# A change to a kernel

A Trainium2 kernel in Tile. Each change is traced through the code before it is run; then its result is given, and at the end why.

## The inputs

From the reference program:

~~~python
D_MODEL = 1024
BATCH = 1
SEQ = 512
DEPTH = 1
PLE_DIM = 256
MLA_HEADS = 8
MLA_NOPE_DIM = 64
MLA_ROPE_DIM = 32
MLA_V_DIM = 64
Q_LORA_RANK = 384
KV_LORA_RANK = 256
SB_HEADS = 8
SB_HEAD_DIM = 64
MLA_WIDTH = MLA_HEADS * MLA_V_DIM
SB_WIDTH = SB_HEADS * SB_HEAD_DIM
MIX_WIDTH = MLA_WIDTH + SB_WIDTH
IN_SPLITS = (Q_LORA_RANK,
             Q_LORA_RANK + KV_LORA_RANK,
             Q_LORA_RANK + KV_LORA_RANK + MLA_ROPE_DIM,
             Q_LORA_RANK + KV_LORA_RANK + MLA_ROPE_DIM + SB_WIDTH,
             Q_LORA_RANK + KV_LORA_RANK + MLA_ROPE_DIM + 2 * SB_WIDTH)
IN_COLS = Q_LORA_RANK + KV_LORA_RANK + MLA_ROPE_DIM + 3 * SB_WIDTH
ROPE_THETA = 10000.0
Q_BLOCK = 128
N_EXPERTS = 32
TOP_K = 4
D_FF = 1024
SWIGLU_LIMIT = 7.0
SWIGLU_ALPHA = 1.702
EXPERT_BLOCK = 128
RMS_EPS = 1e-6
MAX_POS_OFFSET = 4096
kernel_name = "hybrid_mla_stickbreak_moe_ple"
_drawn_inputs = setup_inputs
def setup_inputs(seed: int = 0) -> dict:
    key = jax.random.key(seed)
    ks = jax.random.split(key, 24)
    def nrm(k, shape, scale):
        return jax.random.normal(k, shape, jnp.float32) * scale
    def gain(k, shape):
        return 1.0 + 0.05 * jax.random.normal(k, shape, jnp.float32)
    offsets = jax.random.randint(ks[2], (BATCH, 1), 0, MAX_POS_OFFSET, dtype=jnp.int32)
    positions = offsets + jnp.arange(SEQ, dtype=jnp.int32)[None, :]
    return {
        'x': nrm(ks[0], (BATCH, SEQ, D_MODEL), 1.0),
        'p': nrm(ks[1], (DEPTH, BATCH, SEQ, PLE_DIM), 1.0),
        'positions': positions,
        'w_in': nrm(ks[3], (DEPTH, D_MODEL, IN_COLS), D_MODEL ** -0.5),
        'g_attn': gain(ks[4], (DEPTH, D_MODEL)),
        'g_cq': gain(ks[5], (DEPTH, Q_LORA_RANK)),
        'w_uq': nrm(ks[6], (DEPTH, Q_LORA_RANK, MLA_HEADS * (MLA_NOPE_DIM + MLA_ROPE_DIM)), Q_LORA_RANK ** -0.5),
        'g_ckv': gain(ks[7], (DEPTH, KV_LORA_RANK)),
        'w_ukv': nrm(ks[8], (DEPTH, KV_LORA_RANK, MLA_HEADS * (MLA_NOPE_DIM + MLA_V_DIM)), KV_LORA_RANK ** -0.5),
        'g_out_mla': gain(ks[9], (DEPTH, MLA_WIDTH)),
        'g_out_sb': gain(ks[10], (DEPTH, SB_WIDTH)),
        'w_o': nrm(ks[11], (DEPTH, MIX_WIDTH, D_MODEL), MIX_WIDTH ** -0.5),
        'g_moe': gain(ks[12], (DEPTH, D_MODEL)),
        'w_router': nrm(ks[13], (DEPTH, D_MODEL, N_EXPERTS), D_MODEL ** -0.5),
        'b_router': nrm(ks[14], (DEPTH, N_EXPERTS), 0.01),
        'w_gu': nrm(ks[15], (DEPTH, N_EXPERTS, D_MODEL, 2 * D_FF), D_MODEL ** -0.5),
        'b_gu': nrm(ks[16], (DEPTH, N_EXPERTS, 2 * D_FF), 0.01),
        'w_dn': nrm(ks[17], (DEPTH, N_EXPERTS, D_FF, D_MODEL), D_FF ** -0.5),
        'b_dn': nrm(ks[18], (DEPTH, N_EXPERTS, D_MODEL), 0.01),
        'g_ple': gain(ks[19], (DEPTH, D_MODEL)),
        'w_ple_gate': nrm(ks[20], (DEPTH, D_MODEL, D_MODEL), D_MODEL ** -0.5),
        'w_ple_proj': nrm(ks[21], (DEPTH, PLE_DIM, D_MODEL), PLE_DIM ** -0.5),
        'g_final': gain(ks[22], (D_MODEL,)),
    }
def setup_inputs(seed=0):
    import zlib
    import numpy as np
    out = dict(_drawn_inputs(seed))
    spreads = {}
    factors = {'b_router': 2.859, 'b_gu': 8.0, 'b_dn': 8.0, 'g_ple': 8.0}
    for name, (base, spread) in spreads.items():
        noise = np.random.default_rng([zlib.crc32(name.encode()), seed]).standard_normal(out[name].shape)
        drawn = base * np.exp(spread * noise) if base else spread * noise
        out[name] = __import__('jax').numpy.asarray(drawn.astype(out[name].dtype))
    for name, factor in factors.items():
        out[name] = (out[name] * factor).astype(out[name].dtype)
    return out
~~~

## The kernel

This version passes the check below. Parts that the changes do not touch are left out, as marked.

~~~python
import math
from contextlib import ExitStack
import concourse.bass as bass
import concourse.tile as tile
from concourse import mybir
from concourse.bass import ds
from concourse._compat import with_exitstack
F32 = mybir.dt.float32
F16 = mybir.dt.float16
BF16 = mybir.dt.bfloat16
I32 = mybir.dt.int32
U32 = mybir.dt.uint32
# ... lines 13 to 16 left out
P = 128
D = 1024
SEQ = 512
NT = SEQ // P
KD = D // P
NE = 32
# ... lines 23 to 28 left out
CAPS = [128, 128] + [128] * 4 + [112] * 2 + [96] * 4 + [80] * 6 + [72] * 2 + [64] * 12
MAXBLK = 48
SHIFT = 1200
RUNS = [0, 1]
for _i in range(15):
    RUNS += [2 + _i, 31 - _i]
@with_exitstack
def hybrid_layer(ctx: ExitStack, tc: tile.TileContext, x, p, positions, w_in, g_attn, g_cq, w_uq, g_ckv,
                 w_ukv, g_out_mla, g_out_sb, w_o, g_moe, w_router, b_router, w_gu, b_gu, w_dn, b_dn,
                 g_ple, w_ple_gate, w_ple_proj, g_final, out):
    nc = tc.nc
    V, A, G, PE, SY = nc.vector, nc.scalar, nc.gpsimd, nc.tensor, nc.sync
    def bc(ap, n):
        return ap.to_broadcast(n)
    x, out = x[0], out[0]
    p = p[0, 0]
    w_in, w_uq, w_ukv, w_o = w_in[0], w_uq[0], w_ukv[0], w_o[0]
    w_gu, b_gu, w_dn, b_dn = w_gu[0], b_gu[0], w_dn[0], b_dn[0]
    cst = ctx.enter_context(tc.tile_pool(name="cst", bufs=1))
# ... lines 48 to 53 stand in the diff
    T16 = 6
    ap_ = att.enter_context(tc.tile_pool(name="att", bufs=1, reuse_waits="tile"))
    po = att.enter_context(tc.tile_pool(name="po", bufs=2, space=PSUM, reuse_waits="tile"))
    pz = att.enter_context(tc.tile_pool(name="pz", bufs=2, space=PSUM, reuse_waits="tile"))
    pm = att.enter_context(tc.tile_pool(name="pm", bufs=2, space=PSUM, reuse_waits="tile"))
    def tmp32():
        return ap_.tile([P, 512], F32, name="t32", tag="t32", bufs=6)
    def load(name, ap, kk, n, eng=None, pool=None):
        r = (pool or rawp).tile([P, 4096], F32, name="raw", tag="raw")
        v = r[:, :kk * n].rearrange("p (k n) -> p k n", k=kk)
        if ap is not None:
            (eng or SY).dma_start(v, ap)
        return v
    def split_pieces(v, n):
        t = hlp.tile([P, 2, 4096], F16, name="whl", tag="raw")
        hv, lv = (t[:, q].rearrange("p (k n) -> p k n", k=v.shape[1]) for q in range(2))
        w = v.shape[2] // n
# ... lines 71 to 75 left out
    def split(v, scales=None, pool=None):
        kk, n = v.shape[1], v.shape[2]
        t = (pool or hlp).tile([P, 2, 4096], F16, name="whl", tag="raw")
        hv, lv = (t[:, q, :kk * n].rearrange("p (k n) -> p k n", k=kk) for q in range(2))
        if scales is None:
            for k in range(0, kk, -(-kk // 2)):
                q = slice(k, min(kk, k + -(-kk // 2)))
                A.activation(hv[:, q], v[:, q], AF.Copy, scale=SW)
                V.scalar_tensor_tensor(lv[:, q], v[:, q], SW, hv[:, q], op0=OP.mult, op1=OP.subtract)
        else:
            for k in range(kk):
                A.activation(hv[:, k], v[:, k], AF.Copy, scale=scales[:, k:k + 1])
                V.scalar_tensor_tensor(lv[:, k], v[:, k], scales[:, k:k + 1], hv[:, k], op0=OP.mult,
                                       op1=OP.subtract)
        return hv, lv
    def kview(ap):
        return ap.rearrange("(k p) f -> p k f", p=P)
    acc = cst.tile([P, NT, D], F32, name="acc")
    xv = x.rearrange("(i p) d -> p i d", p=P)
    for i in range(NT):
        SY.dma_start(acc[:, i], xv[:, i])
    wiv = kview(w_in)
    r_qs = load("qs", None, KD, 512)
    for m in range(4):
        SY.dma_start(r_qs[:, :, m * P:(m + 1) * P], wiv[:, :, 672 + m * P:672 + (m + 1) * P])
    posi = ap_.tile([NT, 2 * P], I32, name="posi", tag="t16h", bufs=T16)[:, :P]
    A.dma_start(posi, positions[0].rearrange("(i p) -> i p", p=P))
    t_ = tmp32()
    rows, jp, posr = t_[:48, :P], t_[:, P:2 * P], t_[:NT, 2 * P:3 * P]
    r0 = 0
    gcol = {}
    for name, g in (("attn", g_attn), ("cq", g_cq), ("ckv", g_ckv), ("om", g_out_mla), ("os", g_out_sb),
                    ("moe", g_moe), ("ple", g_ple)):
# ... lines 109 to 117 left out
    identb = ap_.tile([P, P], BF16, name="identb")
    V.tensor_copy(identb, identf)
    cmask = ap_.tile([P, P], BF16, name="cmask")
    V.tensor_scalar(cmask, jp, 0.0, NEG, op0=OP.is_gt, op1=OP.mult)
    smask = ap_.tile([P, P], BF16, name="smask")
    V.tensor_scalar(smask, jp, 0.0, NEG, op0=OP.is_le, op1=OP.mult)
    ntri = ap_.tile([P, P], F16, name="ntri")
# ... lines 125 to 129 left out
    before = cst.tile([P, P], F16, name="before")
    V.tensor_scalar(before, jp, 0.0, None, op0=OP.is_gt)
    slots = cst.tile([P, P], F16, name="slots")
    G.iota(slots, pattern=[[1, P]], base=-SHIFT, channel_multiplier=0, allow_small_or_imprecise_dtypes=True)
# ... lines 134 to 139 left out
    freq = ap_.tile([P, 16], F32, name="freq")
# ... lines 141 to 144 left out
    def rstd_of(ss, n, mul=1.0, name="rs"):
        w = ss.shape[1]
        r = small.tile([P, w], F32, name=name, bufs=4)
# ... lines 148 to 175 left out
    post = small.tile([P, NT], F32, name="post")
    V.tensor_copy(post, pps[:, :NT])
    t_ = tmp32()
    ang, nrd = (t_[:, q * 64:(q + 1) * 64].rearrange("p (i f) -> p i f", i=NT) for q in range(2))
# ... lines 180 to 190 left out
    sin_t = ap_.tile([P, NT, 16], F32, name="sin_t")
    A.activation(sin_t, ang, AF.Sin)
    V.scalar_tensor_tensor(ang, ang, -1.0, ang, op0=OP.mult, op1=OP.max)
    V.tensor_scalar(ang, ang, -1.0, math.pi / 2, op0=OP.mult, op1=OP.add)
    cos_t = ap_.tile([P, NT, 16], F32, name="cos_t")
    sin_i = A.activation(cos_t, ang, AF.Sin)
    junk = cst.tile([P, D], BF16, name="junk")
    epsc = cst.tile([P, 1], F32, name="epsc")
    V.memset(epsc, EPS)
    xs2 = [s8p.tile([P, 2, D], F32, name="xs", tag="s8") for _ in range(2)]
    xs = [xs2[i // 2][:, i % 2] for i in range(NT)]
    for i in range(NT):
        ss = small.tile([P, 1], F32, name="ss", bufs=4)
        A.activation(junk, acc[:, i], AF.Square, accum_out=ss)
        sq_ = A.activation(ss, ss, AF.Sqrt, scale=1.0 / D, bias=epsc)
        r = small.tile([P, 1], F32, name="rx", bufs=4)
        V.reciprocal(r, ss)
        V.tensor_scalar(xs[i], acc[:, i], r, None, op0=OP.mult)
    pl_ = A.preload_act_table_set("natural_log_exp_and_others")
# ... lines 210 to 217 stand in the diff
            PE.transpose(ps[:, i * P:(i + 1) * P], xs[i][:, k * P:(k + 1) * P], identf)
        hl(uTh[:, k], uTl[:, k], ps, gc("attn")[:, k:k + 1])
    sqh = s8p.tile([P, 8, SEQ], F16, name="sqh", tag="s8")
    sql = s8p.tile([P, 8, SEQ], F16, name="sql", tag="s8")
    def sb_unit(w, off, m, scale):
        ps = mmp()
        for k in range(KD):
            mm3(ps, w[0][:, k, m * P:(m + 1) * P], w[1][:, k, m * P:(m + 1) * P], uTh[:, k], uTl[:, k],
                k == 0, k == KD - 1)
        hl(sqh[:, off + m], sql[:, off + m], ps, scale / S)
    def tok_proj(ps, ah, al, w, c0, c1):
        kk = w[0].shape[1]
        for k in range(kk):
# ... lines 231 to 252 stand in the diff
        V.tensor_scalar(cs[:, :n], cs[:, :n], r, None, op0=OP.mult)
        if nr:
            V.tensor_scalar(kr[:, i], ps[:, n:n + nr], 1.0 / S, None, op0=OP.mult)
            rope(kr[:, i:i + 1], i, 1)
        def rest():
            tp = ptp()
            for k in range(n // P):
                PE.transpose(tp[:, k * P:(k + 1) * P], cs[:, k * P:(k + 1) * P], identf)
            hl(tk(th, i), tk(tl, i), tp[:, :n].rearrange("p (k t) -> p k t", t=P), SX)
        return rest
# ... lines 263 to 269 stand in the diff
        V.tensor_tensor(t2, x1, sb, op=OP.mult)
        V.tensor_tensor(x1, x1, cb, op=OP.mult)
        V.tensor_tensor(x2, x2, cb, op=OP.mult)
        V.tensor_tensor(x1, x1, t1, op=OP.subtract)
        V.tensor_tensor(x2, x2, t2, op=OP.add)
    wrt = ap_.tile([P, KD, NE], F32, name="wrt")
    SY.dma_start(wrt, kview(w_router[0]))
    brt = ap_.tile([P, NE], F32, name="brt")
    SY.dma_start(brt, b_router.to_broadcast([P, NE]))
    rmoe = ap_.tile([P, NT], F32, name="rmoe")
    M16 = rm.tile([P, NT, NE], F16, name="M16")
# ... lines 281 to 287 stand in the diff
    st256 = rm.tile([64, 2], F16, name="st256")
    def router_w():
        V.tensor_scalar(erow, slotf[:96, :NE].rearrange("p (o e) -> p o e", o=1).to_broadcast([96, 3, NE]), -1.0, 31.0,
                        op0=OP.mult, op1=OP.add)
        V.tensor_scalar(erow[:, :, 0:1], erow[:, :, 0:1], 200000.0, None, op0=OP.add)
        V.tensor_scalar(erow[:, :, 1:2], erow[:, :, 1:2], 100000.0, None, op0=OP.add)
        t96 = tmp32()[:96, :96]
        V.tensor_tensor(t96, erow.rearrange("p a e -> p (a e)"), identf[:96, :96], op=OP.mult)
        V.tensor_reduce(ecol, t96, axis=AX.X, op=OP.add)
        V.memset(permbd, 0.0)
        V.tensor_tensor(st256, identf[:64, 0:2], identf[:64, 32:34], op=OP.add)
        V.tensor_scalar(st256, st256, SW, None, op0=OP.mult)
        V.tensor_tensor(wrt, wrt, gc("moe").rearrange("p (k o) -> p k o", o=1).to_broadcast([P, KD, NE]), op=OP.mult)
        V.tensor_scalar(brt, brt, SX, None, op0=OP.mult)
    def bias_l():
        later["bgr"] = load("bgu", None, 1, 2 * D)[:, 0]
        for q in range(2):
            SY.dma_start(later["bgr"][q * 32:(q + 1) * 32], b_gu)
    def bias_w():
        b = later["bgr"]
        for c in range(0, 2 * D, 512):
            t = ap_.tile([P, 512], F16, name="bth", tag="t16h", bufs=T16)[32:64]
            A.activation(btab[0:32, c:c + 512], b[0:32, c:c + 512], AF.Copy, scale=SX)
            A.activation(t, b[32:64, c:c + 512], AF.Copy, scale=SX)
            V.scalar_tensor_tensor(btab[32:64, c:c + 512], b[32:64, c:c + 512], SX, t, op0=OP.mult, op1=OP.subtract)
    wq = {}
    vmh = ap_.tile([P, NT, 512], F16, name="vmh")
    vml = ap_.tile([P, NT, 512], F16, name="vml")
    kT = {}
    def head_transposes(t, th, tl):
        for g in range(2):
            ps = ptp()
            for h in range(4):
                PE.transpose(ps[:96, h * P:(h + 1) * P], t[:, g * 4 + h], identf)
            hl(th[:, g * 4:(g + 1) * 4], tl[:, g * 4:(g + 1) * 4],
# ... lines 323 to 330 stand in the diff
            ps = mmp()
            tok_proj(ps, tk(ckh, i), tk(ckl, i), wq["kv"], hg * 512, (hg + 1) * 512)
            v = ps.rearrange("p (h c) -> p h c", h=4)
            A.activation(t[:, hg * 4:(hg + 1) * 4, :64], v[:, :, :64], AF.Copy, scale=1.0 / S)
            vh = vmh[:, i, hg * 256:(hg + 1) * 256].rearrange("p (h c) -> p h c", h=4)
# ... lines 336 to 342 stand in the diff
            ps = mmp()
            tok_proj(ps[:, :384], tk(cqh, i), tk(cql, i), wq["q"], hg * 384, (hg + 1) * 384)
            A.activation(t[:, hg * 4:(hg + 1) * 4], ps[:, :384].rearrange("p (h c) -> p h c", h=4), AF.Copy,
                         scale=1.0 / S)
        rope(t[:, :, 64:], i, 8)
        later["q", i] = lambda: head_transposes(t, tk(qT[0][:96], i), tk(qT[1][:96], i))
    def tmp16():
        return (ap_.tile([P, 512], F16, name="t16h", tag="t16h", bufs=T16),
                ap_.tile([P, 512], F16, name="t16l", tag="t16l", bufs=T16))
    def sb_stages(i, hs, o):
        w = len(hs) * (i + 1) * P
        q_ = slice(i * P, (i + 1) * P)
        st = {}
        def blk(t, n, j):
            c = (n * (i + 1) + j) * P
            return t[:, c:c + P]
# ... lines 359 to 381 left out
        def sums():
            for n in range(len(hs)):
                for j in range(i + 1):
                    for jj in range(j, i + 1):
                        for s_ in st["s"]:
                            PE.matmul(blk(st["z"], n, j), ntri if jj == j else nones, blk(s_, n, jj), start=False,
# ... lines 388 to 395 left out
        def pv():
            ah, al = st["a"]
            for n, h in enumerate(hs):
                for j in range(i + 1):
                    mm3(o()[:, h], blk(ah, n, j), blk(al, n, j), vsh[:, j, h * 64:(h + 1) * 64],
                        vsl[:, j, h * 64:(h + 1) * 64], j == 0, j == i)
        return scores, soft, sums, probs, pv
    mla_scale = 96 ** -0.5
    def mla_stages(i, hs, o, rsum):
# ... lines 405 to 407 left out
        def scores():
            qh, ql = (tk(t_, i) for t_ in qT)
            ps = pz.tile([P, 512], F32, name="s", tag="s")
            for m, h in enumerate(hs):
                r = ps[:, m * n:(m + 1) * n]
                mm3(r, qh[:96, h], ql[:96, h], kT[0][:96, h, :n], kT[1][:96, h, :n], True, False)
                PE.matmul(r[:, n - P:], identb, cmask, start=False, stop=True, skip_group_check=True)
            st["s"] = ps
        def soft():
            ps = st["s"]
            mx = small.tile([P, 4], F32, name="mx", bufs=4)
# ... lines 419 to 429 left out
        def parts():
# ... lines 431 to 439 left out
        return scores, soft, transposes, parts, pv
# ... lines 441 to 446 left out
    dense = []
    def fill(ns):
        while dense and ns > 0:
            c, f = dense.pop(0)
# ... lines 451 to 457 left out
    def rsum_of(i):
        if i not in rs_t:
            rs_t[i] = small.tile([P, 8], F32, name="rsum", bufs=3)
        return rs_t[i]
    def group_out(i, g):
        ps = acco.pop((i, g))
        o = ap_.tile([P, 512], F32, name="o", tag="qkt", bufs=2)
        if g == 0:
            rsum = rs_t.pop(i)
            rr = small.tile([P, 8], F32, name="rr")
            V.tensor_scalar(rsum, rsum, 1024.0 * SX, None, op0=OP.mult)
            V.reciprocal(rr, rsum)
            V.tensor_tensor(o.rearrange("p (h d) -> p h d", h=8), ps,
                            rr.rearrange("p (h o) -> p h o", o=1).to_broadcast([P, 8, 64]), op=OP.mult)
        else:
            A.activation(o, ps.rearrange("p h d -> p (h d)"), AF.Copy, scale=1.0 / (1024.0 * SX))
        ss = small.tile([P, 1], F32, name="sso", bufs=4)
# ... lines 475 to 477 left out
        def rest():
            if i not in mT:
                mT[i] = (ap_.tile([P, KD, P], F16, name="mTh", tag="m2", bufs=2),
                         ap_.tile([P, KD, P], F16, name="mTl", tag="m2", bufs=2))
# ... lines 482 to 492 left out
    def route_a(i):
        ss = small.tile([P, 1], F32, name="ssm", bufs=4)
        A.activation(junk, acc[:, i], AF.Square, accum_out=ss)
        G.tensor_scalar(rmoe[:, i:i + 1], ss, 1.0 / D, EPS, op0=OP.mult, op1=OP.add)
        G.tensor_tensor(rmoe[:, i:i + 1], rmoe[:, i:i + 1], mhalf[:, :1], op=OP.pow)
        hT = []
        for q in range(2):
# ... lines 500 to 502 left out
            t = tmp32()
            if q:
                V.tensor_copy(t, tp)
            else:
                A.activation(t, tp, AF.Copy)
            hT.append(t)
        later["h", i] = hT
    def route_b(i):
        hT = later.pop(("h", i))
        ps = mmp()
        for k in range(KD):
            PE.matmul(ps[:, :NE], hT[k // 4][:, (k % 4) * P:(k % 4 + 1) * P], wrt[:, k], start=k == 0, stop=k == KD - 1)
        lg = small.tile([P, NE], F32, name="lg")
        V.scalar_tensor_tensor(lg, ps[:, :NE], rmoe[:, i:i + 1], brt, op0=OP.mult, op1=OP.add)
        t8 = small.tile([P, 8], F32, name="t8v")
        i8 = small.tile([P, 8], U32, name="i8v")
        V.max(t8, lg)
# ... lines 520 to 526 stand in the diff
            V.tensor_reduce(M16[:, i], eq.rearrange("p k e -> p e k"), axis=AX.X, op=OP.add)
        for ii in range(NT - 1, i - 1, -1):
            PE.matmul(ps[:, NE:2 * NE], before if ii == i else onesm, M16[:, ii], start=ii == NT - 1, stop=ii == i)
        V.scalar_tensor_tensor(posf[:, i], M16[:, i], -float(SHIFT), ps[:, NE:2 * NE], op0=OP.mult, op1=OP.add)
        def gates():
            nmx = small.tile([P, 1], F32, name="nmx")
            V.tensor_scalar(nmx, t8[:, 0:1], -1.0 / SX, None, op0=OP.mult)
            ex = small.tile([P, NE], F32, name="ex")
            A.activation(ex, lg, AF.Exp, scale=1.0 / SX, bias=nmx)
            V.tensor_tensor(ex, ex, M16[:, i], op=OP.mult)
            gs = small.tile([P, 1], F32, name="gs")
            V.tensor_reduce(gs, ex, axis=AX.X, op=OP.add)
            V.reciprocal(gs, gs)
            V.tensor_scalar(gs, gs, SX, None, op0=OP.mult)
            hl(X3[:, i, 0], X3[:, i, 1], ex, gs)
        return gates
    def u_parts(i, q):
        c = slice(q * 512, (q + 1) * 512)
        un = tmp32()
        V.scalar_tensor_tensor(un, acc[:, i, c], rmoe[:, i:i + 1], gmb[:, c], op0=OP.mult, op1=OP.mult)
        hl(uhl[0][:, i, c], uhl[1][:, i, c], un, SX)
    def run_units(us, ns):
        n = len(us)
        for k in range(n + 2):
            now = us[k] if k < n else []
            prev = us[k - 1] if 0 < k <= n else []
            old = us[k - 2] if k >= 2 else []
            for u in prev:
                u[2]()
            for u in now:
                u[0]()
            for u in prev:
                u[3]()
            for u in now:
                u[1]()
# ... lines 562 to 567 stand in the diff
        else:
            gu = w_gu[ds(reg, 1)].rearrange("o d f -> (o d) f")
            dn = w_dn[ds(reg, 1)].rearrange("o d f -> (o d) f")
        gv, dv = kview(gu), kview(dn)
        r = []
        for q in (0, 2, 1, 3):
            r.append(lambda pool=None, q=q: load("gu", gv[:, :, q * 512:(q + 1) * 512], KD, 512, pool=pool))
        for q in range(2):
            r.append(lambda pool=None, q=q: load("dn", dv[:, q * 4:(q + 1) * 4], 4, D, pool=pool))
        return r
    loaders = {}
    wpv = kview(w_ple_gate[0])
    loaders["t"] = [lambda pool: load("pj", kview(w_ple_proj[0]), 2, D, pool=pool),
                    lambda pool: load("g0", wpv[:, :, :512], KD, 512, pool=pool),
                    lambda pool: load("g1", wpv[:, :, 512:], KD, 512, pool=pool)]
    def load_chunk(s_, q):
        if s_ not in loaders:
            reg = s_ if s_ < 2 else SY.value_load(order[0:1, s_:s_ + 1], min_val=0, max_val=NE - 1)
            loaders[s_] = chunk_loads(reg)
        return loaders[s_][q](pool=raw2 if nld % 4 >= 2 else rawp)
    jobs = [(s_, q) for s_ in RUNS for q in range(6)] + [("t", q) for q in range(3)]
    raws, parts = {}, {}
# ... lines 590 to 601 stand in the diff
        sb_unit(w_qs, 0, m, 0.5)
    w_ks = split(r_ks)
    r_vs = load("vs", wiv[:, :, 1696:2208], KD, 512)
    for m in range(4):
        sb_unit(w_ks, 4, m, 0.25)
    w_vs = split(r_vs)
    r_cq = load("cq", wiv[:, :, 0:384], KD, 384)
    for i in range(NT):
# ... lines 610 to 616 stand in the diff
        later["w"] = split(r_ckv)
        later["r_uq"] = load("uq", kview(w_uq), 3, 768)
    def uq_w():
        wq["kv"] = split(later["r_ukv"], gc("ckv", gw))
        wq["q"] = split(later["r_uq"], gc("cq", gw))
    def ukv_l():
        later["r_ukv"] = load("ukv", kview(w_ukv), 2, 1024)
    for i in range(NT):
        dense.append((3900, lambda i=i: c_first(i, w_cq, 384, 0, cqh, cql)))
        if i == 1:
            dense.append((0, ckv_w))
        if i:
            dense.append((200, lambda i=i: later[i - 1, 384]()))
    dense.append((0, ukv_l))
    for i in range(NT):
        dense.append((2900, lambda i=i: c_first(i, later["w"], 256, 32, ckh, ckl)))
        dense.append((200, (lambda i=i: later[i - 1, 256]()) if i else (lambda: later[3, 384]())))
        if i == 0:
            dense.append((0, uq_w))
    dense.append((200, lambda: later[3, 256]()))
    for i in range(NT):
        dense.append((2600, lambda i=i: kv_unit(i)))
        dense.append((400, lambda i=i: later["k", i]()))
    dense.append((2900, lambda: q_unit(3)))
    dense.append((400, lambda: later["q", 3]()))
    def sb_units(i):
        return [sb_stages(i, hs, lambda: acc_o(i, 1)) for hs in units(i)]
    def mla_units(i):
        return [mla_stages(i, hs, lambda: acc_o(i, 0), lambda: rsum_of(i)) for hs in units(i)]
    def zipped(a, b):
        n = max(len(a), len(b))
        r = []
        for k in range(n):
            r.append(a[k * len(a) // n:(k + 1) * len(a) // n] + b[k * len(b) // n:(k + 1) * len(b) // n])
        return r
    def wo_split(n):
        wq["o", n] = split(later["r_wo", n], gw[:, gcol["om"][0]:gcol["om"][0] + 8])
    run_units([[u] for u in sb_units(3)], 6200)
# ... lines 655 to 660 stand in the diff
    dense.append((0, lambda: wo_load(1)))
    for i in (2, 1, 0):
        dense.append((2900, lambda i=i: q_unit(i)))
        dense.append((400, lambda i=i: later["q", i]()))
    dense.append((0, router_w))
    rest = [group_out(3, 1)]
    run_units(zipped(mla_units(3), sb_units(2)), 1300)
    fill(1e9)
    def route(i):
        later["g", i] = route_b(i)
    for i in (3, 2, 1, 0):
        rest.append(group_out(i, 0))
        if i == 3:
            dense.append((0, lambda: wo_split(0)))
# ... lines 675 to 686 stand in the diff
            dense.append((5200, lambda i=i, n=n: wo_unit(i, n)))
            if i == 0:
                dense.append((0, lambda n=n: u_parts(1, n)))
        dense.append((1700, lambda i=i: route_a(i)))
        dense.append((1000, lambda i=i: route(i)))
        if i:
            dense.append((0, lambda i=i: later["g", i]()))
            rest = [group_out(i - 1, 1)]
            us = zipped(mla_units(i - 1), sb_units(i - 2) if i > 1 else [])
            run_units(us, 11000 / (len(us) + 2))
    fill(1e9)
    for q in range(2):
        u_parts(0, q)
# ... lines 700 to 707 stand in the diff
    pg_ = moe.enter_context(tc.tile_pool(name="pg", bufs=2, space=PSUM, reuse_waits="tile"))
    uh, ul = uhl
    issue(RUN)
    def pg(name="pg"):
        return pg_.tile([P, 512], F32, name=name, tag="pg")
    slots2 = mk.tile([P, P], F16, name="slots2")
    G.iota(slots2.rearrange("p (a s) -> p a s", a=2), pattern=[[0, 2], [1, 64]], base=-SHIFT, channel_multiplier=0,
           allow_small_or_imprecise_dtypes=True)
    XT = mk.tile([96, NT, P], F16, name="XT")
    XS = mk.tile([P, NT, 3, NE], F16, name="XS")
    XP = mk.tile([P, NT, NE], F32, name="XP")
    perm256 = mk.tile([64, NE], F16, name="perm256")
    perm1 = mk.tile([96, NE], F16, name="perm1")
    eid = mk.tile([NE, 2], F16, name="eid")
    srt = mk.tile([P, 2, NE], F32, name="srt")
    def sort_rank():
        M3 = mk.tile([P, NT, 3, NE], F16, name="M3")
        V.tensor_copy(M3, M16.rearrange("p i (o e) -> p i o e", o=1).to_broadcast([P, NT, 3, NE]))
# ... lines 726 to 736 left out
        V.tensor_copy(eid[:, 1:2], cps[:NE, NE:NE + 1])
        gtm = mk.tile([96, NE], F32, name="gtm")
        rank = mk.tile([96, 1], F32, name="rank")
        V.tensor_scalar(gtm, krow, kcol, None, op0=OP.is_gt)
        V.tensor_reduce(rank, gtm, axis=AX.X, op=OP.add)
        V.tensor_scalar(perm1, slotf[:96, :NE], rank, None, op0=OP.is_equal)
        V.tensor_scalar(perm256, slotf[:64, :NE], rank[:64], SW, op0=OP.is_equal, op1=OP.mult)
        for a in range(3):
            V.tensor_copy(permbd[a * 32:(a + 1) * 32, a], perm1[a * 32:(a + 1) * 32])
        V.tensor_copy(X3[:, :, 2], posf)
    def sort_cols():
        xps = pg_.tile([P, 1024], F16, name="xps", tag="pg")
        for i in range(NT):
            PE.transpose(xps[:96, i * P:(i + 1) * P], X3[:, i].rearrange("p a e -> p (a e)"), ident)
        V.tensor_copy(XT.rearrange("q i t -> q (i t)"), xps[:96, :SEQ])
        sps = pg()
# ... lines 753 to 758 stand in the diff
        for i in range(NT):
            PE.matmul(xs_ps[:, i * 96:(i + 1) * 96], XT[:, i], permbd.rearrange("q a s -> q (a s)"), start=True,
                      stop=True)
        V.tensor_copy(XS.rearrange("p i a s -> p (i a s)"), xs_ps[:, :NT * 96])
        V.tensor_copy(XP, xs_ps[:, :NT * 96].rearrange("p (i a s) -> p i a s", i=NT, a=3)[:, :, 2])
    tot = mk.tile([1, 1], I32, name="tot")
    binfo = mk.tile([P, 3], F32, name="binfo")
    bstart = mk.tile([P, MAXBLK], F32, name="bstart")
    bint = mk.tile([1, 2, MAXBLK], I32, name="bint")
    def over_blocks():
        caps = mk.tile([P, NE], F32, name="caps")
        s0 = 0
        while s0 < NE:
            s1 = s0
            while s1 < NE and CAPS[s1] == CAPS[s0]:
                s1 += 1
            G.memset(caps[:, s0:s1], float(CAPS[s0]))
# ... lines 776 to 803 left out
    def over_rows():
        bps = pg()
        for a in range(3):
            PE.transpose(bps[:, a * P:(a + 1) * P], binfo[:, a:a + 1].to_broadcast([P, P]), identf)
# ... lines 808 to 811 left out
    for n in range(2):
        for q in range(2):
            SY.dma_start(bdr[n][q * 32:(q + 1) * 32], b_dn[:, n * 512:(n + 1) * 512])
    bdh, bdl = (mp.tile([P, D], F16, name="bd", tag="yl", bufs=4)[:64] for _ in range(2))
# ... lines 816 to 818 left out
    def bias_down(tiles):
        for i in tiles:
            for n in range(2):
                ps = pg()
                for q, b_ in enumerate((bdh, bdl)):
                    PE.matmul(ps, XT[:64, i], b_[:, n * 512:(n + 1) * 512], start=q == 0, stop=q == 1)
                V.scalar_tensor_tensor(acc[:, i, n * 512:(n + 1) * 512], ps, 1.0 / S,
                                       acc[:, i, n * 512:(n + 1) * 512], op0=OP.mult, op1=OP.add)
# ... lines 827 to 832 left out
    def gather(oh, gate, c, dup, parts=True):
        cc = 2 * c if dup else c
        if parts:
            xT = mp.tile([P, 2, KD, P], F16, name="xT", tag="xT", bufs=2)
        else:
            xT = mp.tile([P, KD, P], F32, name="xTf", tag="xT", bufs=2)
        for n in range(2 if parts else 1):
            us = (uhl[n],) if parts else uhl
            for q in range(2):
# ... lines 842 to 847 left out
                A.activation((xT[:, n] if parts else xT)[:, q * 4:(q + 1) * 4, :c],
                             ps[:, :4 * c].rearrange("p (k c) -> p k c", k=4), AF.Copy, scale=1.0 if parts else SW)
# ... lines 850 to 859 left out
        ohT = mp.tile([P, SEQ], F16, name="ohT", bufs=4)
        A.activation(ohT[:cc], tp[:cc, :SEQ], AF.Copy)
        return xT, gcl, ohT
    def up_half(wg, wl_, xT, brow, j, c):
        hs = []
        for off, get in ((0, wg), (D, wl_)):
            w = get()
            ps = ph_.tile([P, 512], F32, name="hps", tag="ph")
            for m in range(4):
                o = ps[:, m * c:(m + 1) * c]
                col = off + j * 512 + m * P
                PE.matmul(o, btab[:, col:col + P], brow.to_broadcast([64, c]), start=True, stop=False)
                f = slice(m * P, (m + 1) * P)
                for k in range(KD):
                    if not isinstance(w, tuple):
                        PE.matmul(o, w[:, k, f], xT[:, k, :c], start=False, stop=k == KD - 1)
# ... lines 876 to 879 left out
                    PE.matmul(o, wlo, xT[:, 0, k, :c], start=False, stop=k == KD - 1)
            hs.append(ps[:, :4 * c])
# ... lines 882 to 900 left out
    def down(y, act, raw, w, j, c, last):
        for m in range(4):
            for n in range(2):
                first, end = j == 0 and m == 0, last and m == 3
                cols = slice(n * 512, (n + 1) * 512)
                if w is None:
                    PE.matmul(y[n][:c], act[:, m], raw[:, m, cols], start=first, stop=end, skip_group_check=True)
# ... lines 908 to 915 left out
    def y_out(y, gcl, c):
        yh = mp.tile([P, D], F16, name="yh", tag="yh", bufs=4)
        yl = mp.tile([P, D], F16, name="yl", tag="yl", bufs=4)
        for n in range(2):
            s_ = slice(n * 512, (n + 1) * 512)
            A.activation(yh[:c, s_], y[n][:c], AF.Copy, scale=gcl[:c])
            V.scalar_tensor_tensor(yl[:c, s_], y[n][:c], gcl[:c], yh[:c, s_], op0=OP.mult, op1=OP.subtract)
        return yh, yl
    def combine(group):
        for i in range(NT):
            for n in range(2):
                ps = pg()
                last = len(group) - 1
                for e, (yh, yl, ohT, c) in enumerate(group):
# ... lines 930 to 934 left out
    def overflow():
        nover = nc.values_load(tot[0:1, 0:1], min_val=0, max_val=MAXBLK)
        with tc.For_i(0, nover, 1) as b:
            lds = chunk_loads(SY.value_load(bint[0:1, 1, ds(b, 1)], min_val=0, max_val=NE - 1))
            rp = V.value_load(bint[0:1, 0, ds(b, 1)], min_val=0, max_val=NE - 1)
            xc = mp.tile([P, NT, 1], F32, name="xc")
            V.tensor_copy(xc, XP[:, :, ds(rp, 1)])
            st = mp.tile([P, 1], F32, name="st")
            V.tensor_copy(st, bstart[:, ds(b, 1)])
            V.tensor_scalar(xc, xc, st, None, op0=OP.subtract)
            gt = mp.tile([P, NT, 2], F16, name="gt")
            for q in range(2):
                V.tensor_copy(gt[:, :, q:q + 1], XS[:, :, q, ds(rp, 1)])
            br = mp.tile([64, 1], F16, name="br")
            V.tensor_copy(br, perm256[:, ds(rp, 1)])
            xT, gcl, ohT = gather(onehots(lambda i: xc[:, i], P, False), lambda i: gt[:, i], P, False, parts=False)
            acts = [up_half(lambda: lds[2 * j](pool=hl2), lambda: lds[2 * j + 1](pool=hl2), xT, br, j, P)
                    for j in range(2)]
            y = [py_.tile([P, 512], F32, name="y", tag="py") for _ in range(2)]
# ... lines 954 to 974 stand in the diff
        oh = onehots(lambda i: pos[:, i, s_:s_ + 1], c, c <= 64)
        if between is not None:
            between()
        X_ = X3 if s_ < 2 else XS
        return gather(oh, lambda i: X_[:, i, 0:2, s_], c, c <= 64)
    def at(ns_, k):
        for f in extra.pop((ns_, k), ()):
# ... lines 982 to 990 stand in the diff
        cc = 2 * c if c <= 64 else c
        xT, gcl, ohT = nxt
        brow = st256[:, s_:s_ + 1] if s_ < 2 else perm256[:, s_:s_ + 1]
        acts = []
        for j in range(2):
            acts.append(up_half(lambda: take(s_, 2 * j), lambda: take(s_, 2 * j + 1), xT, brow, j, c))
            at(ns_, j + 1)
        if ns_ + 1 < NE:
            nxt = prep(RUNS[ns_ + 1])
        y = [py_.tile([P, 512], F32, name="y", tag="py") for _ in range(2)]
        for j in range(2):
            w = take(s_, 4 + j)
            raw = raws.pop((s_, 4 + j))
            down(y, acts[j] if w is None else act_split(acts[j], c), raw, w, j, c, j == 1)
        at(ns_, 3)
        group.append(y_out(y, gcl, cc) + (ohT, cc))
        if len(group) == 2:
            combine(group)
            group = []
        at(ns_, 4)
        at(ns_ + 1, 0)
    assert not extra
    moe.close()
    tp_ = ctx.enter_context(tc.tile_pool(name="tail", bufs=1, reuse_waits="tile"))
    pt_ = ctx.enter_context(tc.tile_pool(name="pt", bufs=4, space=PSUM, reuse_waits="tile"))
    def tps_(name="tp"):
        return pt_.tile([P, 512], F32, name=name, tag="tp")
    pin = tp_.tile([P, NT, 256], F32, name="pin")
    A.dma_start(pin, p.rearrange("(i p) d -> p i d", p=P))
    gfb = tp_.tile([P, D], F32, name="gfb")
    A.dma_start(gfb, g_final.rearrange("(o d) -> o d", o=1).to_broadcast([P, D]))
    pTh = tp_.tile([P, 2, SEQ], F16, name="pTh")
    pTl = tp_.tile([P, 2, SEQ], F16, name="pTl")
    for k in range(2):
        ps = tps_()
        for i in range(NT):
            PE.transpose(ps[:, i * P:(i + 1) * P], pin[:, i, k * P:(k + 1) * P], identf)
        hl(pTh[:, k], pTl[:, k], ps, SX)
    wp = take("t", 0)
    pp_ = tp_.tile([P, NT, D], F32, name="pp")
    for i in range(NT):
# ... lines 1032 to 1035 left out
    w_g = [take("t", 1), take("t", 2)]
    hs_ = tp_.tile([P, NT, D], F32, name="hs")
    for i in range(NT):
        ss = small.tile([P, 1], F32, name="ss", bufs=4)
        A.activation(junk, acc[:, i], AF.Square, accum_out=ss)
        r = rstd_of(ss, D)
        V.tensor_scalar(hs_[:, i], acc[:, i], r, None, op0=OP.mult)
    gTh = s8p.tile([P, KD, SEQ], F16, name="gTh", tag="s8")
    gTl = s8p.tile([P, KD, SEQ], F16, name="gTl", tag="s8")
    for k in range(KD):
# ... lines 1046 to 1050 left out
    for i in range(NT):
# ... lines 1052 to 1058 left out
        ss = small.tile([P, 1], F32, name="ssf", bufs=4)
        A.activation(junk, acc[:, i], AF.Square, accum_out=ss)
        r = rstd_of(ss, D)
        V.scalar_tensor_tensor(acc[:, i], acc[:, i], r, gfb, op0=OP.mult, op1=OP.mult)
        SY.dma_start(ov[:, i], acc[:, i])
_INS = ['x', 'p', 'positions', 'w_in', 'g_attn', 'g_cq', 'w_uq', 'g_ckv', 'w_ukv', 'g_out_mla', 'g_out_sb', 'w_o',
        'g_moe', 'w_router', 'b_router', 'w_gu', 'b_gu', 'w_dn', 'b_dn', 'g_ple', 'w_ple_gate', 'w_ple_proj',
        'g_final']
_OUTS = [((1, 512, 1024), 'float32')]
def kernel(**inputs):
# ... lines 1069 to 1075 left out
    for name in _INS:
        a = _np.ascontiguousarray(inputs[name])
        arrays[f"in_{name}_dram"] = a
        args.append(nc.dram_tensor(f"in_{name}_dram", a.shape, _mybir.dt.from_np(a.dtype), kind="ExternalInput").ap())
    for i, (shape, dtype) in enumerate(_OUTS):
        dt = _mybir.dt.from_np(_np.dtype(dtype))
        args.append(nc.dram_tensor(f"out_{i}_dram", shape, dt, kind="ExternalOutput").ap())
# ... lines 1083 to 1087 left out
~~~

## The check

Each version is built for the chip and then run in the instruction-level simulator with its race detector on. The run must end, and the outputs must be finite and agree with the reference within bounds. A version can fail by a data race, a semaphore race, a deadlock, NaN or inf, wrong values, a read of memory that it has not written, or a refusal by the build. The simulator fills memory that was never written with NaN and refuses most reads of bytes that still belong to an earlier tile. Tile gives a tile its slot at its first write; tiles of one tag take their slots in the order in which the code first writes them, while other ready work may be reordered; a deadlock over slots is found when the kernel is built.

## Change 1, to the kernel above

~~~diff
--- before.py
+++ after.py
@@ -48,6 +48,8 @@
     rawp = ctx.enter_context(tc.tile_pool(name="rawp", bufs=2))
     hlp = ctx.enter_context(tc.tile_pool(name="hlp", bufs=2))
     small = ctx.enter_context(tc.tile_pool(name="small", bufs=2))
+    raw2 = ctx.enter_context(tc.tile_pool(name="raw2", bufs=2, reuse_waits="tile"))
+    hl2 = ctx.enter_context(tc.tile_pool(name="hl2", bufs=1, reuse_waits="tile"))
     s8p = ctx.enter_context(tc.tile_pool(name="s8p", bufs=2, reuse_waits="tile"))
     rm = ctx.enter_context(tc.tile_pool(name="rm", bufs=1, reuse_waits="tile"))
     att = ExitStack()
@@ -210,8 +212,8 @@
     for dep in (sq_, sin_i):
         tc.add_manual_dep(pl_.ins, dep.ins.name, mybir.DependencyInfo(mybir.DependencyClass.NoSync,
                           mybir.DependencyReason.DATA), reason="table order")
-    uTh = ap_.tile([P, KD, SEQ], F16, name="uTh", tag="t8", bufs=2)
-    uTl = ap_.tile([P, KD, SEQ], F16, name="uTl", tag="t8", bufs=2)
+    t_ = raw2.tile([P, 2, KD, SEQ], F16, name="uT", tag="raw")
+    uTh, uTl = t_[:, 0], t_[:, 1]
     for k in range(KD):
         ps = mmp("xtp")
         for i in range(NT):
@@ -231,22 +233,23 @@
             mm3(ps, ah[:, k], al[:, k], w[0][:, k, c0:c1], w[1][:, k, c0:c1], k == 0, k == kk - 1)
     def tk(t, i):
         return t[:, :, i * P:(i + 1) * P]
-    vsh = ap_.tile([P, NT, 512], F16, name="vsh", tag="vs", bufs=2)
-    vsl = ap_.tile([P, NT, 512], F16, name="vsl", tag="vs", bufs=2)
+    t_ = raw2.tile([P, 16, 512], F16, name="vscq", tag="raw")
+    vsh, vsl, cqh, cql = t_[:, :4], t_[:, 4:8], t_[:, 8:11], t_[:, 11:14]
     def vs_unit(i, w):
         ps = mmp()
         tok_proj(ps, tk(uTh, i), tk(uTl, i), w, 0, 512)
         hl(vsh[:, i], vsl[:, i], ps, SX / S)
-    cqh = ap_.tile([P, 3, SEQ], F16, name="cqh")
-    cql = ap_.tile([P, 3, SEQ], F16, name="cql")
     ckh = ap_.tile([P, 2, SEQ], F16, name="ckh", tag="m2", bufs=2)
     ckl = ap_.tile([P, 2, SEQ], F16, name="ckl", tag="m2", bufs=2)
     kr = ap_.tile([P, NT, 32], F32, name="kr")
+    cs3 = ap_.tile([P, 3, 384], F32, name="cs", tag="cs")
+    ncs = [0]
     def c_unit(i, w, n, nr, th, tl):
         ps = mmp()
         tok_proj(ps[:, :n + nr], tk(uTh, i), tk(uTl, i), w, 0, n + nr)
         ss = small.tile([P, 1], F32, name="ssc", bufs=4)
-        cs = ap_.tile([P, 384], F32, name="cs", tag="cs", bufs=3)
+        cs = cs3[:, ncs[0] % 3]
+        ncs[0] += 1
         A.activation(cs[:, :n], ps[:, :n], AF.Copy, scale=1.0 / S)
         A.activation(junk[:, :n], ps[:, :n], AF.Square, scale=1.0 / S, accum_out=ss)
         r = rstd_of(ss, n)
@@ -263,7 +266,7 @@
     def rope(x12, i, h):
         cb = cos_t[:, i:i + 1].to_broadcast([P, h, 16])
         sb = sin_t[:, i:i + 1].to_broadcast([P, h, 16])
-        t = small.tile([P, 2, 8, 16], F32, name="rt")
+        t = small.tile([P, 2, 8, 16], F32, name="rt", tag="rt", bufs=1)
         x1, x2 = x12[:, :, :16], x12[:, :, 16:]
         t1, t2 = t[:, 0, :h], t[:, 1, :h]
         V.tensor_tensor(t1, x2, sb, op=OP.mult)
@@ -281,7 +284,7 @@
     posf = rm.tile([P, NT, NE], F32, name="posm")
     X3 = rm.tile([P, NT, 3, NE], F16, name="X3")
     btab = rm.tile([64, 2 * D], F16, name="btab")
-    uhl, gmb = [], None
+    uhl = []
     erow = rm.tile([96, 3, NE], F32, name="erow")
     ecol = rm.tile([96, 1], F32, name="ecol")
     permbd = rm.tile([96, 3, NE], F16, name="permbd")
@@ -323,8 +326,8 @@
                ps[:96].rearrange("p (h t) -> p h t", h=4), SX)
     def kv_unit(i):
         if i == 0:
-            kT[0] = ap_.tile([P, 8, SEQ], F16, name="kTh", tag="t8", bufs=2)
-            kT[1] = ap_.tile([P, 8, SEQ], F16, name="kTl", tag="t8", bufs=2)
+            t_ = raw2.tile([P, 2, 8, SEQ], F16, name="kT", tag="raw")
+            kT[0], kT[1] = t_[:, 0], t_[:, 1]
         t = ap_.tile([P, 8, 96], F32, name="kt", tag="qkt", bufs=2)
         V.tensor_copy(t[:, :, 64:], kr[:, i:i + 1].to_broadcast([P, 8, 32]))
         for hg in range(2):
@@ -336,7 +339,8 @@
             vl = vml[:, i, hg * 256:(hg + 1) * 256].rearrange("p (h c) -> p h c", h=4)
             hl(vh, vl, v[:, :, 64:], SX / S)
         later["k", i] = lambda: head_transposes(t, tk(kT[0][:96], i), tk(kT[1][:96], i))
-    qT = [ap_.tile([P, 8, SEQ], F16, name=n_) for n_ in ("qTh", "qTl")]
+    t_ = hl2.tile([P, 2, 8, SEQ], F16, name="qT", tag="raw")
+    qT = [t_[:, 0], t_[:, 1]]
     def q_unit(i):
         t = ap_.tile([P, 8, 96], F32, name="qt", tag="qkt", bufs=2)
         for hg in range(2):
@@ -520,7 +524,7 @@
         V.max_index(i8, t8, lg)
         idf = small.tile([P, 4], F32, name="idf")
         V.tensor_copy(idf, i8[:, :4])
-        eq = small.tile([P, 4, NE], F32, name="eq", bufs=1)
+        eq = small.tile([P, 4, 2 * NE], F32, name="eq", tag="rt", bufs=1)[:, :, :NE]
         V.tensor_tensor(eq, slotf[:, :NE].rearrange("p (o e) -> p o e", o=1).to_broadcast([P, 4, NE]),
                         idf.rearrange("p (k o) -> p k o", o=1).to_broadcast([P, 4, NE]), op=OP.is_equal)
         with nc.allow_low_precision(reason="zeros and one 1"):
@@ -562,6 +566,7 @@
             fill(ns)
             for u in old:
                 u[4]()
+    later = {}
     def chunk_loads(reg):
         if isinstance(reg, int):
             gu, dn = w_gu[reg], w_dn[reg]
@@ -590,12 +595,26 @@
     nld, nsp, nhl = 0, 0, 0
     RUN, AHEAD = 4, 2
     order = rm.tile([1, NE], I32, name="order")
-    raw2 = None
     def issue(upto):
         nonlocal nld
-        while nld < min(upto, len(jobs)):
+        while nld < min(upto, len(jobs)) and (jobs[nld][0] in (0, 1) or "order" in later):
             raws[jobs[nld]] = load_chunk(*jobs[nld])
             nld += 1
+    NATIVE = [c < 128 for c in CAPS]
+    def advance(upto):
+        nonlocal nsp, nhl
+        while nsp <= min(upto, len(jobs) - 1):
+            issue(nsp + RUN)
+            j = jobs[nsp]
+            if j[1] == 5 and NATIVE[j[0]]:
+                parts[j] = None
+            else:
+                parts[j] = split(raws[j], pool=hlp if nhl % 3 else hl2)
+                nhl += 1
+            nsp += 1
+    def take(s_, q):
+        advance(jobs.index((s_, q)) + AHEAD)
+        return parts.pop((s_, q))
     w_qs = split_pieces(r_qs, 4)
     r_ks = load("ks", wiv[:, :, 1184:1696], KD, 512)
     for m in range(4):
@@ -610,7 +629,6 @@
         vs_unit(i, w_vs)
     w_cq = split(r_cq)
     r_ckv = load("ckv", wiv[:, :, 384:672], KD, 288)
-    later = {}
     def c_first(i, w, n, nr, th, tl):
         later[i, n] = c_unit(i, w, n, nr, th, tl)
     def ckv_w():
@@ -655,6 +673,8 @@
     fill(1e9)
     def wo_load(n):
         later["r_wo", n] = load("wo%d" % n, kview(w_o)[:, :, n * 512:(n + 1) * 512], KD, 512)
+    gmb = ap_.tile([P, 1152], F32, name="gmb", tag="cs")
+    SY.dma_start(gmb[:, :D], g_moe[0:1].to_broadcast([P, D]))
     bias_l()
     wo_load(0)
     dense.append((0, bias_w))
@@ -675,12 +695,13 @@
             dense.append((0, lambda: wo_split(1)))
             dense.append((0, lambda: issue(2)))
         if i == 1:
-            gmb = ap_.tile([P, D], F32, name="gmb", tag="vs", bufs=2)
-            SY.dma_start(gmb, g_moe[0:1].to_broadcast([P, D]))
+            dense.append((0, lambda: issue(3)))
             uhl += [s8p.tile([P, NT, D], F16, name=n_, tag="s8") for n_ in ("uh", "ul")]
             for ii in (3, 2):
                 for q in range(2):
                     dense.append((300, lambda ii=ii, q=q: u_parts(ii, q)))
+        if i == 0:
+            dense.append((0, lambda: advance(0)))
         for f in rest:
             dense.append((250, f))
         for n in range(2):
@@ -700,8 +721,6 @@
     later["g", 0]()
     att.close()
     moe = ExitStack()
-    raw2 = ctx.enter_context(tc.tile_pool(name="raw2", bufs=2, reuse_waits="tile"))
-    hl2 = ctx.enter_context(tc.tile_pool(name="hl2", bufs=1, reuse_waits="tile"))
     mp = mk = moe.enter_context(tc.tile_pool(name="moe", bufs=1, reuse_waits="tile"))
     ph_ = moe.enter_context(tc.tile_pool(name="ph", bufs=4, space=PSUM, reuse_waits="tile"))
     py_ = moe.enter_context(tc.tile_pool(name="py", bufs=2, space=PSUM, reuse_waits="tile"))
@@ -753,6 +772,7 @@
         PE.matmul(sps[:, 0:NE], eid[:, 0:1].to_broadcast([NE, P]), perm1[:NE], start=True, stop=True)
         PE.matmul(sps[:, NE:2 * NE], eid[:, 1:2].to_broadcast([NE, P]), perm1[:NE], start=True, stop=True)
         V.tensor_copy(order, sps[0:1, :NE])
+        later["order"] = True
         V.tensor_copy(srt.rearrange("p a s -> p (a s)"), sps[:, :2 * NE])
     def sort_perm():
         xs_ps = pg()
@@ -954,21 +974,6 @@
             for j in range(2):
                 down(y, acts[j], lds[4 + j](pool=hl2), None, j, P, j == 1)
             combine([y_out(y, gcl, P) + (ohT, P)])
-    NATIVE = [c < 128 for c in CAPS]
-    def advance(upto):
-        nonlocal nsp, nhl
-        while nsp <= min(upto, len(jobs) - 1):
-            issue(nsp + RUN)
-            j = jobs[nsp]
-            if j[1] == 5 and NATIVE[j[0]]:
-                parts[j] = None
-            else:
-                parts[j] = split(raws[j], pool=hl2 if nhl % 3 == 2 else hlp)
-                nhl += 1
-            nsp += 1
-    def take(s_, q):
-        advance(jobs.index((s_, q)) + AHEAD)
-        return parts.pop((s_, q))
     def prep(s_, between=None):
         c = CAPS[s_]
         pos = posf if s_ < 2 else XP
@@ -982,9 +987,9 @@
             f()
     extra = {(0, 0): [sort_rank], (0, 1): [sort_cols], (0, 2): [sort_perm, bias_parts],
              (0, 3): [over_blocks], (1, 0): [over_rows, lambda: bias_down((0, 1))], (1, 1): [lambda: bias_down((2, 3))],
-             (1, 4): [overflow]}
+             (3, 4): [overflow]}
     group = []
-    nxt = prep(0, lambda: advance(0))
+    nxt = prep(0, lambda: advance(1))
     at(0, 0)
     for ns_, s_ in enumerate(RUNS):
         c = CAPS[s_]
~~~

### Trace

1. Hunks in diff order.
 - `raw2` (bufs=2) and `hl2` (bufs=1) are opened at the top, before `s8p`, and their later opening is deleted.
 - `uTh`/`uTl` become halves of one `raw2` tile, tag "raw".
 - `vsh, vsl, cqh, cql` become slices of one `raw2` tile. `cs` becomes three rows of one tile `cs3`.
 - The `rope` temporary gets tag "rt" with bufs=1, and `eq` shares that tag. `gmb` leaves the `uhl` line.
 - `kT` goes to `raw2`, and `qT` to `hl2`.
 - `later = {}`, `NATIVE`, `advance` and `take` move up. `issue` gets a condition on "order". The split pool changes from `hl2 if nhl % 3 == 2` to `hlp if nhl % 3 else hl2`.
 - `gmb` takes tag "cs". `issue(3)` and `advance(0)` enter `dense`. `later["order"] = True` is set in `sort_cols`.
 - `overflow` moves from `(1, 4)` to `(3, 4)`. `prep(0, ...)` now calls `advance(1)`.

2. Shapes. A "raw" slot is 4096 × 4 = 16384 bytes. `uT` is 2·8·512·2 = 16384, `vscq` is 16·512·2 = 16384, and `kT` and `qT` are 16384 each. The slices `:4, 4:8, 8:11, 11:14` give 4, 4, 3 and 3 rows of 512, as the old tiles had. All fit.

3. Space during attention. Added: 3 × 16384 = 49152. Removed: "t8" 16384, "vs" 8192, cqh/cql 6144, qT 16384, together 47104. The second `rt` buffer (1024) and `eq` (512) also go. `cs3` is 3·384·4 = 4608, as three `cs` tiles were, and `gmb` is 1152·4 = 4608. The net growth is 512 bytes. The full total cannot be formed with lines left out, so this stays a small open risk.

4. Does the `raw2` order during attention close a cycle? First writes run uT, vscq, kT, job 2, job 3. `kT` needs uT's slot. The last readers of uT are the `c_first` entries, queued before `kv_unit(0)`. Job 2 comes from `issue(3)`, queued at i == 1. The last readers of `vscq` are `pv` of `sb_units(0)`, run in the i == 2 trip, and `q_unit(0)`, drained before the loop. Job 3 comes from `advance(0)` → `issue(4)`, queued at i == 0, after `run_units` of `mla_units(0)`, the last reader of `kT`. No cycle.

5. Does `advance(0)` find `hl2` free? nhl = 0, so `0 % 3` is false and the pool is `hl2`. Its single slot held `qT`, last read in `mla_units(0)` scores, already emitted. `hlp` holds the two `wo_split` results there, which explains the new phase. It reads job 0, loaded by `issue(2)`. This closes.

6. `cs3` and `gmb`. `ncs[0] % 3` walks rows 0, 1, 2, 0. Row 0's transposes (`rest`) are queued between the next two `c_first` entries, so row 0 is read before the fourth use. `gmb` is written after `fill(1e9)`, when every `rest` is emitted, and `u_parts` reads `gmb[:, c]` with columns below 1024, all written by the DMA. Closed.

7. `rt`/`eq`. [2,8,16] and [4,64] are both 256 floats. `eq` is sliced to `[:, :, :NE]`, fully written by `is_equal` before the reduce. With bufs=1 each user's reads precede the next user's write in code. Closed.

8. Names. `later` now exists before `issue` reads it. `issue` stops before job 12 until "order" is set at `(0, 1)`. By then take(0,1) has reached `advance(3)` and at most `issue(7)`, so nothing is skipped. The `order` tile is written just before the flag. Closed.

9. Split slots in the expert loop. Take of index J splits through J+2, so jobs J, J+1, J+2 are live. The pools run hl2, hlp, hlp, hl2, hlp, hlp: three slots in rotation. Job 3 (nhl 3) needs job 0's `hl2` slot. Its matmuls are emitted before `take(0, 1)` is called through `get()`. The steady state closes.

10. What holds `hl2` when `overflow` runs? The loop body loads with `lds[2 * j](pool=hl2)` and `lds[4 + j](pool=hl2)`, tag "raw", bufs=1. These need the single slot inside `tc.For_i`, so no split that is read after the loop may sit in it.
 - Old place and phase: at `(1, 4)` the last take was index 11 and splits reach 13. Live ones are jobs 12 and 13, nhl 12 and 13, mod 3 = 0 and 1, both `hlp`. The last `hl2` user was nhl 11, already consumed. Free.
 - New phase at `(1, 4)`: nhl 12 would be in `hl2`, so the move away from there has a reason.
 - New place: RUNS starts 0, 1, 2, 31. The last take before `at(3, 4)` is (31, 5), index 23, so `advance(25)` has run. CAPS[0], CAPS[1] and CAPS[2] are 128, not native. CAPS[31] is 64, native. Jobs 0 to 22 take nhl 0 to 22. Job 23 takes `parts[j] = None` with no increment. Job 24 (3, 0) is nhl 23, 23 % 3 = 2, `hlp`. Job 25 (3, 1) is nhl 24, 24 % 3 = 0, `hl2`.

11. Could job 25's slot be released before the loop? Its reader is `up_half` of ns_ = 4 through `take(3, 1)`, emitted after `at(3, 4)`. Its split is emitted before, in `take(31, 5)`, and tiles of one tag are first written in code order. So the loop's first load into `hl2` waits for matmuls that stand behind the loop.

12. Could those matmuls be moved ahead of the loop? The loop is a separate block with a back edge, and its body cannot be interleaved with the later code; its `up_half` also writes tiles of tag "ph", as those matmuls do, and tiles of one tag are first written in code order, so they stay behind the whole block. Even if the trip count `nover` is 0 at run time, the slot must be assigned when the kernel is built. The count was checked for an off-by-one: with two live splits n, n+1, a free `hl2` needs n % 3 = 1. Here n = 23 gives 2. The place `(5, 4)` would have n = 34, remainder 1, but the code says `(3, 4)`.

13. Other effects of the later overflow place. `group` was emptied by `combine` at ns_ = 3 (odd), so the add into `acc` is not disturbed, and `bint`, `bstart` and `perm256` are written earlier. The raw loads use `rawp` and `raw2`, which the loop body does not touch. Closed.

14. Weighing. The attention-side reuse closes, and the space change is 512 bytes. The fault in steps 10 to 12 is structural and independent of data and schedule: the one-buffer pool `hl2` holds job 25's split across a loop that needs that slot. The cycle is met when the kernel is built, before any value could be wrong. The forecast is a slot deadlock, with a refusal over space as the lesser alternative.

Verdict before the run: it deadlocks (chance of passing: 7 in 100).

### Result

The version deadlocked.

~~~text
DeadlockException: Deadlock detected!
Tile whl_7194 (needed by I-7195, InstActivation from kernel.py::85) is waiting for a slot of tag 'raw' of pool 'hlp' (bufs=2); all of that tag's slots are held by whl_6606, whl_7077.
Tile raw_6843 (needed by I-6713, BassTileLoopBlock from kernel.py::957) is waiting for a slot of tag 'raw' (without tag= or offset=, a tile's tag is its name) of pool 'hl2' (bufs=1); all of that tag's slots are held by whl_6632.
If the tiles on a line above must be live at the same time, raise bufs= for their tag or give some of them another tag.
  line 1088, in kernel: with _tile.TileContext(nc) as tc:
~~~

## Trying a fix

Steps 10 and 11 found this. `raw_6843`, the loop's load at `I-6713`, wants the only `hl2` slot; `whl_6632` fits job 25's split, nhl 24. The `hlp` line is a consequence: `whl_6606` and `whl_7077` fit nhl 23 and 25, and `whl_7194` fits nhl 26, waiting on matmuls behind the loop.

~~~diff
--- before.py
+++ after.py
@@ -988,5 +988,5 @@
     extra = {(0, 0): [sort_rank], (0, 1): [sort_cols], (0, 2): [sort_perm, bias_parts],
              (0, 3): [over_blocks], (1, 0): [over_rows, lambda: bias_down((0, 1))], (1, 1): [lambda: bias_down((2, 3))],
-             (3, 4): [overflow]}
+             (5, 4): [overflow]}
     group = []
     nxt = prep(0, lambda: advance(1))
~~~

Before `at(5, 4)` the last take is index 35, so splits reach job 37. Experts 31 and 30 each skip one split, so jobs 36 and 37 take nhl 34 and 35, both `hlp`. The last `hl2` user is nhl 33, job 34, whose matmuls stand before the loop. `combine` has just emptied `group`. The new phase and early loads stay. The risk is a hidden race or a fault in left-out lines, since this build stopped before simulation; that risk seems moderate. Chance of passing: 83 in 100.

The patched version passed the check.

The pass confirms that `hl2` and `hlp` no longer block the build at `(5, 4)`, and that the rest of change 1 passes the check with it; no hunk was tested alone, and the patched version was not run on a chip. The patch cures the fault for the check. It gives up only the place `(3, 4)`: the overflow blocks now run two experts later. The printed code shows no second place to mend.

## Why change 1 failed

The deciding rule comes from the message together with the code: a loop block starts only when the slots that its body needs for the tiles it first writes are free, so no split that is read behind the loop may hold the one slot of `hl2`. Before the change the same loads were safe: at `(1, 4)` the live splits were nhl 12 and 13, and `nhl % 3 == 2` put both in `hlp`.

On a chip. The build stops while the instructions are being ordered, so no program exists and nothing reaches a chip.

The trace in hindsight. The forecast of a slot deadlock was right. Steps 10 and 11 decided it and hold: the first places job 25 in `hl2` as nhl 24, the second puts its reader behind the loop. Step 12's count holds as well, and the patched version uses the place that it named. That step also extended the rule against interleaving to a loop and took the slot to be needed even for zero trips; the wait of the `BassTileLoopBlock` at build time bears this out. The space doubt of step 3 is settled by the patched version, which keeps the same pools. The trace did not follow the second wait, in `hlp`.

To carry over. When a change alters the phase of a slot rotation or moves a loop block that loads into one of its pools, count, with skipped jobs left out, which splits made before the loop are read after it. None may hold a slot that the loop body needs.
